# A change to a kernel

A Trainium2 kernel in raw Bass. Each change is traced through the code before it is run; then its result is given, and at the end why.

## The inputs

From the reference program:

~~~python
D_MODEL = 1024
BATCH = 1
SEQ = 1024
DEPTH = 2
CHUNK = 64
Q_BLOCK = 128
SB_HEADS = 4
SB_HEAD_DIM = 64
SB_WIDTH = SB_HEADS * SB_HEAD_DIM
SSM_HEADS = 8
SSM_HEAD_DIM = 64
SSM_WIDTH = SSM_HEADS * SSM_HEAD_DIM
SSM_GROUPS = 2
SSM_STATE = 64
SSM_CONV = 4
SSM_CONV_DIM = SSM_WIDTH + 2 * SSM_GROUPS * SSM_STATE
SC_WIDTH = 256
SC_CONV = 3
MIX_WIDTH = SB_WIDTH + SSM_WIDTH + SC_WIDTH
IN_SEGMENTS = (SB_WIDTH, SB_WIDTH, SB_WIDTH,
               SSM_WIDTH, SSM_CONV_DIM, SSM_HEADS,
               SC_WIDTH, SC_WIDTH, SC_WIDTH)
IN_WIDTH = sum(IN_SEGMENTS)
PEER_HEADS = 4
PEER_KEY_DIM = 256
PEER_NKEYS = 128
PEER_TOPK = 16
PEER_EXPERTS = PEER_NKEYS * PEER_NKEYS
TOKEN_BLOCK = 128
EPS = 1e-6
kernel_name = 'hybrid_stickbreak_ssd_shortconv_peer'
_drawn_inputs = setup_inputs
def setup_inputs(seed: int = 0) -> dict:
    key = jax.random.key(seed)
    ks = jax.random.split(key, 20)
    f32 = jnp.float32
    def nrm(k, shape, scale):
        return jax.random.normal(k, shape, f32) * scale
    dt = jnp.exp(jax.random.uniform(ks[6], (DEPTH, SSM_HEADS), f32, math.log(1e-3), math.log(1e-1)))
    return {
        'x': nrm(ks[0], (BATCH, SEQ, D_MODEL), 1.0),
        'norm1_w': 1.0 + nrm(ks[1], (DEPTH, D_MODEL), 0.05),
        'w_in': nrm(ks[2], (DEPTH, D_MODEL, IN_WIDTH), D_MODEL ** -0.5),
        'ssm_conv_w': nrm(ks[3], (DEPTH, SSM_CONV, SSM_CONV_DIM), SSM_CONV ** -0.5),
        'ssm_conv_b': nrm(ks[4], (DEPTH, SSM_CONV_DIM), 0.02),
        'ssm_dt_bias': dt + jnp.log(-jnp.expm1(-dt)),
        'ssm_A_log': jnp.log(jax.random.uniform(ks[7], (DEPTH, SSM_HEADS), f32, 1.0, 16.0)),
        'ssm_D': 1.0 + nrm(ks[8], (DEPTH, SSM_HEADS), 0.1),
        'ssm_norm_w': 1.0 + nrm(ks[9], (DEPTH, SSM_WIDTH), 0.05),
        'sc_conv_w': nrm(ks[10], (DEPTH, SC_CONV, SC_WIDTH), SC_CONV ** -0.5),
        'w_out': nrm(ks[11], (DEPTH, MIX_WIDTH, D_MODEL), MIX_WIDTH ** -0.5),
        'norm2_w': 1.0 + nrm(ks[12], (DEPTH, D_MODEL), 0.05),
        'peer_w_q': nrm(ks[13], (DEPTH, D_MODEL, PEER_HEADS * PEER_KEY_DIM), D_MODEL ** -0.5),
        'peer_sub_keys': nrm(ks[14], (DEPTH, 2, PEER_NKEYS, PEER_KEY_DIM // 2), (PEER_KEY_DIM // 2) ** -0.5),
        'peer_u': nrm(ks[15], (DEPTH, PEER_EXPERTS, D_MODEL), D_MODEL ** -0.5),
        'peer_v': nrm(ks[16], (DEPTH, PEER_EXPERTS, D_MODEL), 0.5),
        'final_norm_w': 1.0 + nrm(ks[17], (D_MODEL,), 0.05),
    }
def setup_inputs(seed=0):
    import zlib
    import numpy as np
    out = dict(_drawn_inputs(seed))
    spreads = {}
    factors = {}
    for name, (base, spread) in spreads.items():
        noise = np.random.default_rng([zlib.crc32(name.encode()), seed]).standard_normal(out[name].shape)
        drawn = base * np.exp(spread * noise) if base else spread * noise
        out[name] = jnp.asarray(drawn.astype(out[name].dtype))
    for name, factor in factors.items():
        out[name] = (out[name] * factor).astype(out[name].dtype)
    return out
~~~

## The kernel

This version passes the check below. Parts that the changes do not touch are left out, as marked.

~~~python
from contextlib import ExitStack
import concourse.bass as bass
from concourse import mybir
F32 = mybir.dt.float32
U32 = mybir.dt.uint32
ALU = mybir.AluOpType
ACT = mybir.ActivationFunctionType
AX = mybir.AxisListType.X
P = 128
D = 1024
KT = D // P
SEQ, DEPTH = 1024, 2
NB = SEQ // P
ITEMS = NB * DEPTH
IN_W = 2824
Q0, K0, V0, Z0, XBC0, DT0, SB0, SC0, SV0 = 0, 256, 512, 768, 1280, 2048, 2056, 2312, 2568
HD = 64
NH_SB, NH_SSM = 4, 8
NEXP = 16384
TOPK, PH = 16, 4
SLOTS = TOPK * PH
EPS = 1e-6
BIG = 1e30
WS = 2
CHUNKS = 2 * KT
# ... lines 26 to 33 stand in the diff
        def sb(name, shape, dt=F32):
            return ctx.enter_context(nc.sbuf_tensor(name, shape, dt))
        def ps(name, shape):
            return ctx.enter_context(nc.psum_tensor(name, shape, F32))
        def sem(name):
            return ctx.enter_context(nc.semaphore(name))
# ... lines 40 to 43 left out
        rows = sb("rows", [P, 24])
        n2row = sb("n2row", [P, D])
        fnrow = sb("fnrow", [P, D])
        ident = sb("ident", [P, P])
        tri = sb("tri", [P, P])
        cmr = sb("cmr", [P, SEQ])
        cst = sb("cst", [P, ITEMS, 3])
# ... lines 51 to 56 left out
        prod = sb("prod", [P, 2, 2 + P])
# ... lines 58 to 60 left out
        xbcT = sb("xbcT", [P, 6, P])
        cur = sb("cur", [P, 3])
        sm = sb("sm", [P, 16])
        dts = sb("dts", [P, 6, 8])
        cd = sb("cd", [P, 8])
        dec = sb("dec", [P, 8])
        negA = sb("negA", [P, 8])
        AR = [sb(f"ar{i}", [P, D]) for i in range(6)]
        cbm = AR[5][:, 0:256].rearrange("p (g l) -> p g l", g=2)
        btok = AR[5][:, 256:384]
        scb = AR[5][:, 384:640].rearrange("p (c t) -> p c t", c=2)
        zs = AR[4][:, 512:1024]
        t8 = sb("t8", [P, 8, TOPK])
        ti = sb("ti", [P, 8, TOPK], U32)
# ... lines 75 to 83 left out
        hP = sb("hP", [P, D])
        xP = sb("xP", [P, D])
        idxP = sb("idxP", [P, SLOTS], U32)
        gateP = sb("gateP", [P, SLOTS])
        dots = sb("dots", [P, SLOTS])
        gel = sb("gel", [P, SLOTS])
        wgt = sb("wgt", [P, SLOTS])
        uring = sb("uring", [P, RU, D])
        vring = sb("vring", [P, RV, D])
        diag = sb("diag", [P, RD, P])
        smP = sb("smP", [P, 4])
        pA = ps("pA", [P, D])
        pB = ps("pB", [P, D])
        pC = ps("pC", [P, 512])
        pD = ps("pD", [P, 512])
        acc = ps("acc", [P, D])
        s_boot = sem("s_boot")
        s_tri = sem("s_tri")
        s_const = sem("s_const")
        s_cst = sem("s_cst")
        s_stream = sem("s_stream")
        s_copy = sem("s_copy")
        s_out = sem("s_out")
        s_par = sem("s_par")
        s_win = [sem(f"s_win{k}") for k in range(KT)]
        s_wst = [sem(f"s_wst{k}") for k in range(WS)]
        s_wused = sem("s_wused")
        s_x = sem("s_x")
        s_hand = sem("s_hand")
        s_dve = sem("s_dve")
        s_act = sem("s_act")
        s_fence = sem("s_fence")
        s_ss1, s_xn, s_hTp, s_hTr = sem("s_ss1"), sem("s_xn"), sem("s_hTp"), sem("s_hTr")
        s_proj = sem("s_proj")
        s_hist, s_qk, s_xbc, s_v, s_ez, s_evd = (sem("s_hist"), sem("s_qk"), sem("s_xbc"), sem("s_v"),
                                                 sem("s_ez"), sem("s_evd"))
        s_cpre, s_cexp, s_cT = sem("s_cpre"), sem("s_cexp"), sem("s_cT")
        s_dtr, s_sp, s_a = sem("s_dtr"), sem("s_sp"), sem("s_a")
        s_xtok, s_acs, s_eacs, s_seg, s_L, s_tok = (sem("s_xtok"), sem("s_acs"), sem("s_eacs"), sem("s_seg"),
                                                    sem("s_L"), sem("s_tok"))
        s_G, s_ydg, s_st, s_ys, s_yn, s_ynT = (sem("s_G"), sem("s_ydg"), sem("s_st"), sem("s_ys"),
                                               sem("s_yn"), sem("s_ynT"))
        s_z, s_zm, s_lg, s_cum, s_w, s_wTp, s_wT, s_pv, s_yT = (
            sem("s_z"), sem("s_zm"), sem("s_lg"), sem("s_cum"), sem("s_w"), sem("s_wTp"), sem("s_wT"),
            sem("s_pv"), sem("s_yT"))
        s_ysb = sem("s_ysb")
        s_mix, s_x2, s_xn2, s_h2, s_h2Tp, s_h2T, s_q2T, s_sc = (
            sem("s_mix"), sem("s_x2"), sem("s_xn2"), sem("s_h2"), sem("s_h2Tp"), sem("s_h2T"),
            sem("s_q2T"), sem("s_sc"))
        s_gd, s_ge, s_route = sem("s_gd"), sem("s_ge"), sem("s_route")
        s_lu = [sem(f"s_lu{k}") for k in range(RU)]
# ... lines 135 to 140 stand in the diff
            def then(ins):
                count[0] += 1
                ins.then_inc(s, 1)
                eng.wait_ge(s, base + count[0])
            return then, count
# ... lines 146 to 149 left out
        def load_layer(sp, layer):
            if layer:
                sp.wait_ge(s_proj, 6 * NB)
            for k in range(KT):
                sp.dma_start(win[:, k, :], w_in[layer, :, k, :]).then_inc(s_win[k], 16)
            if layer:
                sp.wait_ge(s_route, NB)
            sp.dma_start(keysT[:, :, :], keys[layer]).then_inc(s_par, 16)
            sp.dma_start(pk[:, :], pk_in[layer]).then_inc(s_par, 16)
            sp.dma_start(rows[:, :], rows_in[layer:layer + 1, :].to_broadcast((P, 24))).then_inc(s_par, 16)
            sp.dma_start(n2row[:, :], norm2[layer:layer + 1, :].to_broadcast((P, D))).then_inc(s_par, 16)
        def mix_loads(sp, m, layer):
            if layer is None:
                sp.dma_start(xin[:, :], x[0:P, :]).then_inc(s_x, 16)
            else:
                if layer:
                    sp.wait_ge(s_stream, 16 * (m - NB + 1))
                    sp.sem_inc(s_fence, 1)
                sp.wait_ge(s_hand, m)
                sp.sem_inc(s_fence, 1)
                sp.dma_start(xin[:, :], stream[bass.ds(m * P, P), :]).then_inc(s_x, 16)
        def mix_weights(sp, m, first):
            for c in range(CHUNKS):
                if not (first and c < WS):
                    sp.wait_ge(s_wused, m * CHUNKS + c - WS + 1)
                    sp.sem_inc(s_fence, 1)
                if c < KT:
                    src = w_out[bass.ds((m // NB) * D + c * P, P), :]
                else:
                    src = w_q[bass.ds((m // NB) * D + (c - KT) * P, P), :]
                sp.dma_start(wst[:, c % WS, :], src).then_inc(s_wst[c % WS], 16)
# ... lines 181 to 190 stand in the diff
                then(act.activation(sm[:, col:col + 1], total, ACT.Ln, scale=1.0 / width, bias=eps[:, 0:1]))
                then(act.activation(sm[:, col:col + 1], sm[:, col:col + 1], ACT.Exp, scale=-0.5))
            act.wait_ge(s_x, 16 * m + 16)
# ... lines 194 to 199 stand in the diff
            act.activation(kT[:, :, bass.ds((m % NB) * P, P)], pC[:, 256:512].rearrange("p (c t) -> p c t", c=2),
                           ACT.Copy).then_inc(s_qk, 1)
            act.wait_ge(s_hist, m + 1)
            act.wait_ge(s_proj, 6 * m + 2)
            act.activation(pre[:, 0:4, 3:3 + P], pD[:, :].rearrange("p (c t) -> p c t", c=4),
                           ACT.Copy).then_inc(s_xbc, 1)
            act.wait_ge(s_proj, 6 * m + 3)
            act.activation(pre[:, 4:6, 3:3 + P], pB[:, 0:256].rearrange("p (c t) -> p c t", c=2),
# ... lines 208 to 256 stand in the diff
        def mix_pe(pe, m):
            pe.wait_ge(s_xn, m + 1)
            for k in range(KT):
                mm = pe.transpose(pA[:, k * P:(k + 1) * P], AR[0][:, k * P:(k + 1) * P], ident[:, :])
            mm.then_inc(s_hTp, 1)
# ... lines 262 to 283 stand in the diff
            pe.wait_ge(s_xbc, 3 * m + 3)
            pe.matmul(pD[:, 384:392], tri[:, :], dts[:, 3, :], start=True, stop=True)
            for h in range(NH_SSM):
# ... lines 287 to 292 stand in the diff
            for i in range(4):
                pe.transpose(pC[:, i * P:(i + 1) * P], xbcT[:, i, :], ident[:, :])
            pe.transpose(pD[:, 0:P], xbcT[:, 4, :], ident[:, :])
            for g in range(2):
                lo = g * HD
# ... lines 298 to 309 stand in the diff
                               AR[3][:, h * HD:(h + 1) * HD], start=True, stop=True)
            mm.then_inc(s_ydg, 1)
            def scores(h):
                c, lo = h // 2, HD * (h % 2)
                for j in range(2):
# ... lines 315 to 348 stand in the diff
            mm.then_inc(s_h2Tp, 1)
# ... lines 350 to 360 stand in the diff
                               start=True, stop=True)
            mm.then_inc(s_sc, 1)
        def mix_dve(dve, m):
            then, count = chain(dve, s_dve, m * DVE_STEPS)
            tt, ts, stt = dve.tensor_tensor, dve.tensor_scalar, dve.scalar_tensor_tensor
            then(ts(cur[:, :], cst[:, bass.ds(m, 1), :].rearrange("p a c -> p (a c)"), 1.0, None, ALU.mult))
            keep, qoff, first_expert = cur[:, 0:1], cur[:, 1:2], cur[:, 2:3]
            ts(state[:, :, :], state[:, :, :], keep, None, ALU.mult)
# ... lines 369 to 400 stand in the diff
            then(tt(s0, prod[:, :, 0:P], wide(sw[:, 0, :], P), ALU.mult))
# ... lines 402 to 419 stand in the diff
            dve.tensor_copy(btok[:, :], pD[:, 0:P])
            for g in range(2):
# ... lines 422 to 427 stand in the diff
            for g in range(2):
# ... lines 429 to 434 stand in the diff
            dve.wait_ge(s_eacs, m + 1)
            for g in range(2):
                lo = g * HD
                tt(state[lo:lo + HD, :, :], state[lo:lo + HD, :, :],
                   cd[lo:lo + HD, 4 * g:4 * g + 4, None].to_broadcast((HD, 4, HD)), ALU.mult)
            for g in range(2):
                ins = tt(h8(y)[:, 4 * g:4 * g + 4, :], (pB, pA)[g][:, 512:768].rearrange("p (h d) -> p h d", h=4),
                         wide(dts[:, 5, 4 * g:4 * g + 4], HD), ALU.mult)
            then(ins)
            for g in range(2):
                lo = g * HD
                ins = tt(state[lo:lo + HD, :, :], state[lo:lo + HD, :, :],
                         pC[lo:lo + HD, 256 * g:256 * g + 256].rearrange("p (h d) -> p h d", h=4), ALU.add)
# ... lines 448 to 479 stand in the diff
            sq = (P, PH, TOPK, TOPK)
            for h in range(PH):
                ins = tt(cand[:, h, :, :], t8[:, 2 * h, :, None].to_broadcast((P, TOPK, TOPK)),
                         t8[:, 2 * h + 1, None, :].to_broadcast((P, TOPK, TOPK)), ALU.add)
# ... lines 484 to 490 stand in the diff
            bpf = bp[:, :, :].rearrange("p h k -> p (h k)")
            ts(bab[:, 0, :], bpf, 4, None, ALU.logical_shift_right)
            then(ts(bab[:, 1, :], bpf, 15, None, ALU.bitwise_and))
            then(dve.tensor_copy(baf[:, :, :], bab[:, :, :]))
            hot = AR[3][:, :].rearrange("p (s i) -> p s i", s=SLOTS)
            for t in range(2):
                then(tt(hot, wide(baf[:, t, :], TOPK), iota16[:, None, :].to_broadcast((P, SLOTS, TOPK)),
                        ALU.is_equal))
                for h in range(PH):
                    part = hot[:, h * TOPK:(h + 1) * TOPK, :]
                    ins = tt(part, part, tf[:, 2 * h + t, None, :].to_broadcast((P, TOPK, TOPK)), ALU.mult)
                then(ins)
                then(dve.tensor_reduce(eid[:, t, :], hot, AX, ALU.add))
            then(stt(out=eid[:, 0, :], in0=eid[:, 0, :], scalar=float(P), in1=eid[:, 1, :], op0=ALU.mult, op1=ALU.add))
            ts(idxF[:, :], eid[:, 0, :], first_expert, None, ALU.add)
            dve.wait_ge(s_ge, m + 1)
            then(dve.tensor_reduce(gsum[:, 0, :], gateF[:, :, :], AX, ALU.add))
# ... lines 508 to 609 stand in the diff
            mix_loads(sp, 0, None)
            sp.dma_start(cst[:, :, :], cst_in[:, :, :]).then_inc(s_cst, 16)
            load_layer(sp, 0)
            sp.dma_start(fnrow[:, :], fnorm[0:1, :].to_broadcast((P, D))).then_inc(s_cst, 16)
            sp.wait_ge(s_boot, 6)
            sp.dma_start(stream[0:SEQ, :], x[:, :]).then_inc(s_copy, 16)
            sp.wait_ge(s_copy, 16)
            mix_weights(sp, 0, True)
            for layer in range(DEPTH):
                with sp.Fori(layer * NB, (layer + 1) * NB - 1) as n:
# ... lines 620 to 622 left out
                last = (layer + 1) * NB - 1
# ... lines 624 to 628 left out
            sp.wait_ge(s_stream, 16 * ITEMS)
            sp.wait_ge(s_out, 16 * ITEMS)
        @block.gpsimd
        def _(pool):
# ... lines 633 to 642 left out
            pool.iota(cmr[:, :], [[-1, SEQ]], base=0, channel_multiplier=1,
                      allow_small_or_imprecise_dtypes=True).then_inc(s_tri, 1)
            pool.wait_ge(s_tri, 1)
            pool.affine_select(out=ident[:, :], in_=ident[:, :], compare_op=ALU.not_equal, fill=1.0,
                               base=0, pattern=[[-1, P]], channel_multiplier=1)
            pool.affine_select(out=tri[:, :], in_=tri[:, :], compare_op=ALU.is_ge, fill=0.0,
                               base=0, pattern=[[1, P]], channel_multiplier=-1).then_inc(s_boot, 6)
            peer_pool(pool, 0, True)
            with pool.Fori(1, ITEMS) as n:
                peer_pool(pool, n, False)
        @block.vector
        def _(dve):
            dve.wait_ge(s_boot, 6)
# ... lines 656 to 693 stand in the diff
    from concourse import mybir
    from concourse.bass_utils import run_bass_kernel_spmd as run
    a = {k: np.asarray(v) for k, v in inputs.items()}
    def tiles(v):
        return v.reshape(DEPTH, -1, P).transpose(0, 2, 1)
    conv = a["ssm_conv_w"].reshape(DEPTH, 4, 6, P).transpose(0, 3, 1, 2).reshape(DEPTH, P, 24)
    short = a["sc_conv_w"].reshape(DEPTH, 3, 2, P).transpose(0, 3, 1, 2).reshape(DEPTH, P, 6)
    item = np.arange(ITEMS)
    cst = np.stack([item % NB != 0, (item % NB) * P * BIG, (item // NB) * NEXP], -1).astype(np.float32)
    arrays = {
# ... lines 704 to 708 left out
        "pk": np.concatenate([conv, tiles(a["ssm_conv_b"]), short, tiles(a["norm1_w"]),
# ... lines 710 to 721 left out
    stream = nc.dram_tensor("stream", ((ITEMS + NB) * P, D), F32, kind="Internal").ap()
# ... lines 723 to 726 left out
~~~

## The check

Each version is built for the chip and then run in the instruction-level simulator with its race detector on. The run must end, and the outputs must be finite and agree with the reference within bounds. A version can fail by a data race, a semaphore race, a deadlock, NaN or inf, wrong values, a read of memory that it has not written, or a refusal by the build. The simulator fills memory that was never written with NaN and refuses most reads of bytes that still belong to an earlier tile.

## Change 1, to the kernel above

~~~diff
--- before.py
+++ after.py
@@ -26,8 +26,10 @@
 RU, RV, RD = 2, 4, 4
 GRP = 8
 NG = SLOTS // GRP
+VD = RV - 1
+NVD, NVP = SLOTS // RV, SLOTS // RV * (RV - 1)
 CW, CB, SCW, N1, SNW, PKW = 0, 24, 30, 36, 44, 48
-DVE_STEPS = 57
+DVE_STEPS = 58
 ACT_STEPS = 19
 def build(nc, x, w_in, w_out, w_q, keys, pk_in, rows_in, norm2, fnorm, cst_in, peer_u, peer_v, stream, out):
     with ExitStack() as ctx:
@@ -135,6 +137,7 @@
         s_lv = [sem(f"s_lv{k}") for k in range(RV)]
         s_free = sem("s_free")
         s_dot, s_gel, s_wgt, s_diag, s_vused = sem("s_dot"), sem("s_gel"), sem("s_wgt"), sem("s_diag"), sem("s_vused")
+        s_vdve = sem("s_vdve")
         s_xo, s_fr, s_fin = sem("s_xo"), sem("s_fr"), sem("s_fin")
         def chain(eng, s, base):
             count = [0]
@@ -181,10 +184,10 @@
         def peer_stores(sp, n):
             sp.wait_ge(s_xo, n + 1)
             sp.sem_inc(s_fence, 1)
-            sp.dma_start(stream[bass.ds((n + NB) * P, P), :], xP[:, :]).then_inc(s_stream, 16)
+            sp.dma_start(stream[bass.ds((n + NB) * P, P), :], xo).then_inc(s_stream, 16)
             sp.wait_ge(s_fin, n + 1)
             sp.sem_inc(s_fence, 1)
-            sp.dma_start(out[bass.ds((n % NB) * P, P), :], hP[:, :]).then_inc(s_out, 16)
+            sp.dma_start(out[bass.ds((n % NB) * P, P), :], fin).then_inc(s_out, 16)
         def mix_act(act, m):
             then, count = chain(act, s_act, m * ACT_STEPS)
             def root(col, total, width):
@@ -194,6 +197,7 @@
             then(act.activation(AR[0][:, :], xin[:, :], ACT.Square, accum_out=sm[:, 0:1]))
             root(1, sm[:, 0:1], D)
             act.activation(AR[0][:, :], xin[:, :], ACT.Copy, scale=sm[:, 1:2]).then_inc(s_xn, 1)
+            yield 0
             act.wait_ge(s_proj, 6 * m + 1)
             act.activation(qT[:, :, :], pC[:, 0:256].rearrange("p (c t) -> p c t", c=2), ACT.Copy,
                            scale=HD ** -0.5).then_inc(s_qk, 1)
@@ -208,49 +212,66 @@
                            ACT.Copy).then_inc(s_xbc, 1)
             act.activation(prod[:, :, 2:2 + P], pB[:, 256:512].rearrange("p (c t) -> p c t", c=2),
                            ACT.Copy).then_inc(s_xbc, 1)
+            act.wait_ge(s_cpre, m + 1)
+            act.activation(AR[1][:, 0:768], AR[0][:, 0:768], ACT.Exp, scale=-1.0).then_inc(s_cexp, 1)
+            yield 7
             act.wait_ge(s_proj, 6 * m + 5)
             act.activation(dts[:, 0, :], pA[:, 256:264], ACT.Copy)
             act.sem_inc(s_fence, 1)
             act.activation(vc[:, bass.ds(m % NB, 1), :].rearrange("p a c -> p (a c)"), pA[:, 0:256],
                            ACT.Copy).then_inc(s_v, 1)
-            act.wait_ge(s_proj, 6 * m + 6)
-            act.activation(zs[:, :], pA[:, 512:1024], ACT.Exp, scale=-1.0).then_inc(s_ez, 1)
             act.wait_ge(s_dtr, m + 1)
             then(act.activation(dts[:, 1, :], dts[:, 0, :], ACT.Abs))
             then(act.activation(dts[:, 1, :], dts[:, 1, :], ACT.Exp, scale=-1.0))
             act.activation(negA[:, :], rows[:, 8:16], ACT.Exp)
             act.activation(dts[:, 1, :], dts[:, 1, :], ACT.Ln, bias=1.0).then_inc(s_sp, 1)
-            act.wait_ge(s_cpre, m + 1)
-            act.activation(AR[1][:, 0:768], AR[0][:, 0:768], ACT.Exp, scale=-1.0).then_inc(s_cexp, 1)
+            yield 11
+            act.wait_ge(s_proj, 6 * m + 6)
+            act.activation(zs[:, :], pA[:, 512:1024], ACT.Exp, scale=-1.0).then_inc(s_ez, 1)
+            yield 13
             act.wait_ge(s_seg, m + 1)
             act.activation(dts[:, 5, :], dts[:, 4, :], ACT.Exp)
             act.activation(cd[:, :], cd[:, :], ACT.Exp).then_inc(s_eacs, 1)
             act.activation(AR[2][:, :], AR[2][:, :], ACT.Exp).then_inc(s_L, 1)
+            yield 16
             act.wait_ge(s_ys, m + 1)
             then(act.activation(AR[1][:, 0:512], AR[0][:, 0:512], ACT.Square, accum_out=sm[:, 2:3]))
             root(3, sm[:, 2:3], 512)
             act.activation(AR[0][:, 0:512], AR[0][:, 0:512], ACT.Copy, scale=sm[:, 3:4]).then_inc(s_yn, 1)
-            for h in range(NH_SB):
+            def log_part(h):
                 zm, lg = AR[h % 2], AR[2 + h % 2]
                 act.wait_ge(s_zm, NH_SB * m + h + 1)
                 then(act.activation(lg[:, :], zm[:, :], ACT.Abs))
                 then(act.activation(lg[:, :], lg[:, :], ACT.Exp, scale=-1.0))
                 act.activation(lg[:, :], lg[:, :], ACT.Ln, bias=1.0).then_inc(s_lg, 1)
+            yield 18
+            log_part(0)
+            for h in range(NH_SB):
+                yield 18 + 3 * h
                 act.wait_ge(s_cum, NH_SB * m + h + 1)
-                act.activation(zm[:, :], zm[:, :], ACT.Exp).then_inc(s_w, 1)
+                act.activation(AR[h % 2][:, :], AR[h % 2][:, :], ACT.Exp).then_inc(s_w, 1)
+                yield 19 + 3 * h
+                if h + 1 < NH_SB:
+                    log_part(h + 1)
+                yield 20 + 3 * h
                 act.wait_ge(s_wTp, NH_SB * m + h + 1)
                 act.activation(AR[5][:, :], pB[:, :], ACT.Copy).then_inc(s_wT, 1)
+            yield 29
             act.wait_ge(s_pv, NH_SB * (m + 1))
             act.activation(hT[:, 0:2, :], pC[:, 0:256].rearrange("p (c t) -> p c t", c=2),
                            ACT.Copy).then_inc(s_ysb, 1)
+            yield 37
             act.wait_ge(s_x2, m + 1)
             then(act.activation(AR[0][:, :], xin[:, :], ACT.Square, accum_out=sm[:, 4:5]))
             root(5, sm[:, 4:5], D)
             act.activation(AR[0][:, :], xin[:, :], ACT.Copy, scale=sm[:, 5:6]).then_inc(s_xn2, 1)
+            yield 38
             act.wait_ge(s_h2Tp, m + 1)
             act.activation(hT[:, :, :], pB[:, :].rearrange("p (c t) -> p c t", c=KT), ACT.Copy).then_inc(s_h2T, 1)
+            yield 47
             act.wait_ge(s_wused, CHUNKS * m + CHUNKS)
             act.activation(AR[2][:, :], pA[:, :], ACT.Copy).then_inc(s_q2T, 1)
+            yield SLOTS
             act.wait_ge(s_gd, m + 1)
             act.activation(gateF[:, :, :], gateF[:, :, :], ACT.Exp).then_inc(s_ge, 1)
             assert count[0] == ACT_STEPS, count
@@ -262,22 +283,25 @@
             pe.wait_ge(s_hTr, m + 1)
             for k in range(KT):
                 pe.wait_ge(s_win[k], 16 * (m // NB) + 16)
-            def tiles(bank, cols):
+            def tiles(bank, cols, row=0):
                 for i, c0 in enumerate(cols):
+                    yield row + i if row else 0
                     for k in range(KT):
                         mm = pe.matmul(bank[:, i * P:(i + 1) * P], wcols(k, c0), hT[:, k, :],
                                        start=(k == 0), stop=(k == KT - 1))
                 mm.then_inc(s_proj, 1)
-            tiles(pC[:, :], [Q0, Q0 + P, K0, K0 + P])
-            tiles(pD[:, :], [XBC0 + P * i for i in range(4)])
-            tiles(pB[:, 0:512], [XBC0 + 4 * P, XBC0 + 5 * P, SC0, SC0 + P])
-            tiles(pB[:, 512:1024], [SB0, SB0 + P, SV0, SV0 + P])
-            for c0, width, at in ((V0, 256, 0), (DT0, 8, 256), (Z0, 512, 512)):
+            yield from tiles(pC[:, :], [Q0, Q0 + P, K0, K0 + P])
+            yield from tiles(pD[:, :], [XBC0 + P * i for i in range(4)])
+            yield from tiles(pB[:, 0:512], [XBC0 + 4 * P, XBC0 + 5 * P, SC0, SC0 + P])
+            yield from tiles(pB[:, 512:1024], [SB0, SB0 + P, SV0, SV0 + P], 1)
+            for c0, width, at, row in ((V0, 256, 0, 4), (DT0, 8, 256, 6), (Z0, 512, 512, 6)):
                 for k in range(KT):
+                    yield row + width * k // 1024
                     mm = pe.matmul(pA[:, at:at + width], hT[:, k, :], win[:, k, c0:c0 + width],
                                    start=(k == 0), stop=(k == KT - 1))
                 if c0 != V0:
                     mm.then_inc(s_proj, 1)
+            yield 11
             pe.wait_ge(s_a, m + 1)
             pe.wait_ge(s_v, m + 1)
             pe.wait_ge(s_evd, m + 1)
@@ -287,6 +311,7 @@
                 mm = pe.matmul(pA[:, h * P:(h + 1) * P], dts[:, 3, h:h + 1].to_broadcast((P, P)), tri[:, :],
                                start=True, stop=True)
             mm.then_inc(s_acs, 1)
+            yield 12
             pe.wait_ge(s_cT, m + 1)
             pe.wait_ge(s_seg, m + 1)
             pe.wait_ge(s_qk, 2 * m + 2)
@@ -298,12 +323,14 @@
                 mm = pe.matmul((pD, pA)[g][:, P:2 * P], xbcT[lo:lo + HD, 4, :], xbcT[lo:lo + HD, 5, :],
                                start=True, stop=True)
             mm.then_inc(s_xtok, 1)
+            yield 13
             pe.wait_ge(s_tok, m + 1)
             for g in range(2):
                 lo = g * HD
                 pe.matmul((pB, pA)[g][:, 512:768], xbcT[lo:lo + HD, 5, :],
                           state[lo:lo + HD, :, :].rearrange("p h d -> p (h d)"), start=True, stop=True)
             pe.matmul(pC[:, :], btok[:, :], AR[4][:, 0:512], start=True, stop=True).then_inc(s_ydg, 1)
+            yield 14
             pe.wait_ge(s_G, m + 1)
             for h in range(NH_SSM):
                 mm = pe.matmul(pB[:, h * HD:(h + 1) * HD], AR[2][:, h * P:(h + 1) * P],
@@ -315,34 +342,42 @@
                     mm = pe.matmul(pA[:, j * 512:(j + 1) * 512], qT[lo:lo + HD, c, :],
                                    kT[lo:lo + HD, c, j * 512:(j + 1) * 512], start=True, stop=True)
                 mm.then_inc(s_z, 1)
+            yield 15
             pe.wait_ge(s_st, m + 1)
             scores(0)
+            yield 17
             pe.wait_ge(s_yn, m + 1)
             for i in range(4):
                 mm = pe.transpose(pD[:, i * P:(i + 1) * P], AR[0][:, i * P:(i + 1) * P], ident[:, :])
             mm.then_inc(s_ynT, 1)
             for h in range(NH_SB):
                 c, lo = h // 2, HD * (h % 2)
+                yield 17 + 3 * h
                 if h + 1 < NH_SB:
                     pe.wait_ge(s_zm, NH_SB * m + h + 1)
                     scores(h + 1)
+                yield 18 + 3 * h
                 pe.wait_ge(s_w, NH_SB * m + h + 1)
                 for j in range(NB):
                     mm = pe.transpose(pB[:, j * P:(j + 1) * P], AR[h % 2][:, j * P:(j + 1) * P], ident[:, :])
                 mm.then_inc(s_wTp, 1)
+                yield 19 + 3 * h
                 pe.wait_ge(s_wT, NH_SB * m + h + 1)
                 for j in range(NB):
                     mm = pe.matmul(pC[lo:lo + HD, c * P:(c + 1) * P], vc[:, j, h * HD:(h + 1) * HD],
                                    AR[5][:, j * P:(j + 1) * P], start=(j == 0), stop=(j == NB - 1))
                 mm.then_inc(s_pv, 1)
+            yield 28
             pe.wait_ge(s_ysb, m + 1)
             pe.wait_ge(s_yT, m + 1)
             for c in range(KT):
+                yield 28 + c
                 pe.wait_ge(s_wst[c % WS], 16 * (m * (CHUNKS // WS) + c // WS + 1))
                 for j in range(2):
                     mm = pe.matmul(pA[:, j * 512:(j + 1) * 512], hT[:, c, :],
                                    wst[:, c % WS, j * 512:(j + 1) * 512], start=(c == 0), stop=(c == KT - 1))
                 mm.then_inc(s_wused, 1)
+            yield 37
             pe.wait_ge(s_h2, m + 1)
             for k in range(KT):
                 mm = pe.transpose(pB[:, k * P:(k + 1) * P], AR[1][:, k * P:(k + 1) * P], ident[:, :])
@@ -350,11 +385,13 @@
             pe.wait_ge(s_h2T, m + 1)
             for j in range(KT):
                 c = KT + j
+                yield 38 + j
                 pe.wait_ge(s_wst[c % WS], 16 * (m * (CHUNKS // WS) + c // WS + 1))
                 for k in range(KT):
                     mm = pe.matmul(pA[:, j * P:(j + 1) * P], wst[:, c % WS, k * P:(k + 1) * P], hT[:, k, :],
                                    start=(k == 0), stop=(k == KT - 1))
                 mm.then_inc(s_wused, 1)
+            yield 47
             pe.wait_ge(s_q2T, m + 1)
             for j in range(KT):
                 mm = pe.matmul(pB[:, j * P:(j + 1) * P], AR[2][:, j * P:(j + 1) * P], keysT[:, j % 2, :],
@@ -369,32 +406,35 @@
             ts(prod[:, :, 0:2], prod[:, :, P:P + 2], keep, None, ALU.mult)
             ts(pre[:, :, 0:3], pre[:, :, P:P + 3], keep, None, ALU.mult).then_inc(s_hist, 1)
             dve.wait_ge(s_par, 64 * (m // NB) + 64)
+            yield 2
             dve.wait_ge(s_hTp, m + 1)
             tt(hT[:, :, :], pA[:, :].rearrange("p (c t) -> p c t", c=KT), wide(pk[:, N1:N1 + KT], P),
                ALU.mult).then_inc(s_hTr, 1)
-            dve.wait_ge(s_xbc, 3 * m + 3)
-            dve.wait_ge(s_proj, 6 * m + 4)
-            dve.tensor_copy(scb[:, :, :], pB[:, 512:768].rearrange("p (c t) -> p c t", c=2))
-            tt(prod[:, :, 2:2 + P], prod[:, :, 2:2 + P], pB[:, 768:1024].rearrange("p (c t) -> p c t", c=2),
-               ALU.mult)
-            dve.wait_ge(s_v, m + 1)
-            tt(dts[:, 0, :], dts[:, 0, :], rows[:, 0:8], ALU.add).then_inc(s_dtr, 1)
-            dve.wait_ge(s_ez, m + 1)
-            then(ts(zs[:, :], zs[:, :], 1.0, None, ALU.add))
-            then(dve.reciprocal(zs[:, :], zs[:, :]))
-            tt(zs[:, :], zs[:, :], pA[:, 512:1024], ALU.mult).then_inc(s_evd, 1)
-            dve.wait_ge(s_sp, m + 1)
-            then(stt(out=dts[:, 2, :], in0=dts[:, 0, :], scalar=0.0, in1=dts[:, 1, :], op0=ALU.max, op1=ALU.add))
-            stt(out=dts[:, 3, :], in0=dts[:, 2, :], scalar=-1.0, in1=negA[:, :], op0=ALU.mult,
-                op1=ALU.mult).then_inc(s_a, 1)
             c0 = AR[0][:, 0:768].rearrange("p (c t) -> p c t", c=6)
             c1 = AR[1][:, 0:768].rearrange("p (c t) -> p c t", c=6)
             cw = pk[:, CW:CW + 24].rearrange("p (j c) -> p j c", j=4)
+            yield 9
+            dve.wait_ge(s_xbc, 3 * m + 3)
             then(tt(c0, pre[:, :, 0:P], wide(cw[:, 0, :], P), ALU.mult))
             for j in range(1, 4):
                 then(tt(c1, pre[:, :, j:j + P], wide(cw[:, j, :], P), ALU.mult))
                 then(tt(c0, c0, c1, ALU.add))
+                yield 9 + j
             tt(c0, c0, wide(pk[:, CB:CB + 6], P), ALU.add).then_inc(s_cpre, 1)
+            yield 13
+            dve.wait_ge(s_proj, 6 * m + 4)
+            dve.tensor_copy(scb[:, :, :], pB[:, 512:768].rearrange("p (c t) -> p c t", c=2))
+            then(tt(prod[:, :, 2:2 + P], prod[:, :, 2:2 + P], pB[:, 768:1024].rearrange("p (c t) -> p c t", c=2),
+                    ALU.mult))
+            yield 14
+            dve.wait_ge(s_cexp, m + 1)
+            then(ts(c1, c1, 1.0, None, ALU.add))
+            then(dve.reciprocal(c1, c1))
+            yield 15
+            tt(xbcT[:, :, :], c0, c1, ALU.mult).then_inc(s_cT, 1)
+            yield 16
+            dve.wait_ge(s_v, m + 1)
+            tt(dts[:, 0, :], dts[:, 0, :], rows[:, 0:8], ALU.add).then_inc(s_dtr, 1)
             s0 = AR[4][:, 0:256].rearrange("p (c t) -> p c t", c=2)
             s1 = AR[4][:, 256:512].rearrange("p (c t) -> p c t", c=2)
             sw = pk[:, SCW:SCW + 6].rearrange("p (j c) -> p j c", j=3)
@@ -402,18 +442,25 @@
             for j in range(1, 3):
                 then(tt(s1, prod[:, :, j:j + P], wide(sw[:, j, :], P), ALU.mult))
                 then(tt(s0, s0, s1, ALU.add))
-            dve.wait_ge(s_proj, 6 * m + 6)
+            yield 17
+            dve.wait_ge(s_sp, m + 1)
+            then(stt(out=dts[:, 2, :], in0=dts[:, 0, :], scalar=0.0, in1=dts[:, 1, :], op0=ALU.max, op1=ALU.add))
+            stt(out=dts[:, 3, :], in0=dts[:, 2, :], scalar=-1.0, in1=negA[:, :], op0=ALU.mult,
+                op1=ALU.mult).then_inc(s_a, 1)
+            yield 19
+            dve.wait_ge(s_ez, m + 1)
+            then(ts(zs[:, :], zs[:, :], 1.0, None, ALU.add))
+            then(dve.reciprocal(zs[:, :], zs[:, :]))
+            tt(zs[:, :], zs[:, :], pA[:, 512:1024], ALU.mult).then_inc(s_evd, 1)
             then(tt(hT[:, 6:8, :], s0, scb[:, :, :], ALU.mult))
-            dve.wait_ge(s_cexp, m + 1)
-            then(ts(c1, c1, 1.0, None, ALU.add))
-            then(dve.reciprocal(c1, c1))
-            tt(xbcT[:, :, :], c0, c1, ALU.mult).then_inc(s_cT, 1)
+            yield 20
             dve.wait_ge(s_acs, m + 1)
             dve.tensor_copy(cd[:, :], pA[:, P - 1:D:P])
             then(dve.tensor_copy(dts[:, 4, :], pD[:, 384:392]))
             L = AR[2][:, :].rearrange("p (h l) -> p h l", h=NH_SSM)
             then(tt(L, pA[:, :].rearrange("p (h l) -> p h l", h=NH_SSM), wide(dts[:, 4, :], P), ALU.subtract))
             ts(AR[2][:, :], AR[2][:, :], 0.0, None, ALU.min).then_inc(s_seg, 1)
+            yield 22
             xt, xd, xdd = AR[3][:, 512:1024], AR[3][:, 0:512], AR[4][:, 0:512]
             h8 = lambda ap: ap.rearrange("p (h d) -> p h d", h=NH_SSM)
             dve.wait_ge(s_xtok, m + 1)
@@ -422,6 +469,7 @@
                 tt(cbm[:, g, :], (pD, pA)[g][:, P:2 * P], tri[:, :], ALU.mult)
             then(dve.tensor_copy(xt, pC[:, :]))
             then(tt(h8(xd), h8(xt), wide(dts[:, 2, :], HD), ALU.mult))
+            yield 22
             dve.wait_ge(s_L, m + 1)
             then(dve.tensor_copy(dec[:, :], AR[2][:, P - 1:D:P]))
             tt(h8(xdd), h8(xd), wide(dec[:, :], HD), ALU.mult).then_inc(s_tok, 1)
@@ -429,6 +477,7 @@
                 half = L[:, 4 * g:4 * g + 4, :]
                 ins = tt(half, half, cbm[:, g:g + 1, :].to_broadcast((P, 4, P)), ALU.mult)
             ins.then_inc(s_G, 1)
+            yield 23
             y = AR[0][:, 0:512]
             tmp = AR[1][:, 0:512]
             dve.wait_ge(s_ydg, 2 * m + 1)
@@ -448,32 +497,44 @@
             ins.then_inc(s_st, 1)
             then(tt(h8(tmp), h8(xt), wide(rows[:, 16:24], HD), ALU.mult))
             then(tt(y, y, tmp, ALU.add))
+            yield 24
             dve.wait_ge(s_ydg, 2 * m + 2)
             then(tt(y, y, pB[:, 0:512], ALU.add))
             tt(y, y, zs[:, :], ALU.mult).then_inc(s_ys, 1)
+            def masked(h):
+                dve.wait_ge(s_z, NH_SB * m + h + 1)
+                if h >= 2:
+                    dve.wait_ge(s_wTp, NH_SB * m + h - 1)
+                stt(out=AR[h % 2][:, :], in0=cmr[:, :], scalar=qoff, in1=pA[:, :], op0=ALU.add,
+                    op1=ALU.min).then_inc(s_zm, 1)
+            yield 26
             dve.wait_ge(s_ynT, m + 1)
             tt(hT[:, 2:6, :], pD[:, :].rearrange("p (c t) -> p c t", c=4), wide(pk[:, SNW:SNW + 4], P),
                ALU.mult).then_inc(s_yT, 1)
+            masked(0)
             for h in range(NH_SB):
                 zm, lg, cum = AR[h % 2], AR[2 + h % 2], AR[4]
-                dve.wait_ge(s_z, NH_SB * m + h + 1)
-                if h >= 2:
-                    dve.wait_ge(s_wTp, NH_SB * m + h - 1)
-                stt(out=zm[:, :], in0=cmr[:, :], scalar=qoff, in1=pA[:, :], op0=ALU.add,
-                    op1=ALU.min).then_inc(s_zm, 1)
+                yield 27 + 3 * h
                 dve.wait_ge(s_lg, NH_SB * m + h + 1)
                 then(stt(out=lg[:, :], in0=zm[:, :], scalar=0.0, in1=lg[:, :], op0=ALU.max, op1=ALU.add))
+                yield 28 + 3 * h
                 then(dve.tensor_tensor_scan(cum[:, ::-1], lg[:, ::-1], lg[:, ::-1], 0.0, ALU.add, ALU.bypass))
                 tt(zm[:, :], zm[:, :], cum[:, :], ALU.subtract).then_inc(s_cum, 1)
+                yield 29 + 3 * h
+                if h + 1 < NH_SB:
+                    masked(h + 1)
+            yield 45
             dve.wait_ge(s_wused, CHUNKS * m + KT)
             tt(xin[:, :], xin[:, :], pA[:, :], ALU.add).then_inc(s_x2, 1)
+            yield 46
             dve.wait_ge(s_xn2, m + 1)
             tt(AR[1][:, :], AR[0][:, :], n2row[:, :], ALU.mult).then_inc(s_h2, 1)
+            yield 56
             dve.wait_ge(s_sc, m + 1)
             dve.sem_inc(s_fence, 1)
             pl = [pB[:, j * P:(j + 1) * P] for j in range(8)]
             wk = [AR[3][:, j * P:(j + 1) * P] for j in range(8)]
-            top16(dve, then, pl, wk, [t8[:, j, :] for j in range(8)], [ti[:, j, :] for j in range(8)])
+            yield from top16(57, dve, then, pl, wk, [t8[:, j, :] for j in range(8)], [ti[:, j, :] for j in range(8)])
             then(dve.tensor_copy(tf[:, :, :], ti[:, :, :]))
             ht = t8[:, :, :].rearrange("p (h t) k -> p h t k", t=2)
             cand = AR[4][:, :].rearrange("p (h i j) -> p h i j", h=PH, i=TOPK)
@@ -484,7 +545,7 @@
             then(ins)
             dve.sem_inc(s_fence, 1)
             n2 = TOPK * TOPK
-            top16(dve, then, [AR[4][:, h * n2:(h + 1) * n2] for h in range(PH)],
+            yield from top16(SLOTS, dve, then, [AR[4][:, h * n2:(h + 1) * n2] for h in range(PH)],
                   [AR[5][:, h * n2:(h + 1) * n2] for h in range(PH)],
                   [bv[:, h, :] for h in range(PH)], [bp[:, h, :] for h in range(PH)])
             tt(gateF[:, :, :], bv[:, :, :], bv[:, :, 0:1].to_broadcast((P, PH, TOPK)), ALU.subtract).then_inc(s_gd, 1)
@@ -508,102 +569,132 @@
             then(dve.reciprocal(gsum[:, 1, :], gsum[:, 0, :]))
             tt(gateF[:, :, :], gateF[:, :, :], wide(gsum[:, 1, :], TOPK), ALU.mult).then_inc(s_route, 1)
             assert count[0] == DVE_STEPS, count
-        def top16(dve, then, src, work, vals, idxs):
+        def top16(row, dve, then, src, work, vals, idxs):
             def fenced(ins):
                 then(ins)
                 dve.sem_inc(s_fence, 1)
             for s, v in zip(src, vals):
                 ins = dve.max(v[:, 0:8], s)
             fenced(ins)
+            yield row + 1
             for s, w, v, i in zip(src, work, vals, idxs):
                 dve.max_index(i[:, 0:8], v[:, 0:8], s)
                 ins = dve.match_replace(w, v[:, 0:8], s, -3.0e38)
             fenced(ins)
+            yield row + 2
             for w, v in zip(work, vals):
                 ins = dve.max(v[:, 8:16], w)
             fenced(ins)
+            yield row + 3
             for w, v, i in zip(work, vals, idxs):
                 ins = dve.max_index(i[:, 8:16], v[:, 8:16], w)
             then(ins)
+        def pe_rows(k):
+            return k // RV * (RV - 1) + k % RV
+        def gather(pool, ring, slot, table, k, landed):
+            pool.indirect_dma_start(ring[:, slot, :], None, table[:, :],
+                                    bass.IndirectOffsetOnAxis(idxP[:, k:k + 1], 0)).then_inc(landed[slot], 16)
         def peer_pool(pool, n, first):
             pool.wait_ge(s_hand, n + 1)
             pool.sem_inc(s_free, 1)
-            for g in range(NG + 1):
-                for i in range(GRP):
-                    if g < NG:
-                        k = GRP * g + i
-                        if not (first and k < RU):
-                            pool.wait_ge(s_dot, SLOTS * n + k - RU + 1)
-                            pool.sem_inc(s_free, 1)
-                        pool.indirect_dma_start(uring[:, k % RU, :], None, peer_u[:, :],
-                                                bass.IndirectOffsetOnAxis(idxP[:, k:k + 1], 0)).then_inc(
-                                                    s_lu[k % RU], 16)
-                    if g >= 1:
-                        k = GRP * (g - 1) + i
-                        if not (first and k < RV):
-                            pool.wait_ge(s_vused, SLOTS * n + k - RV + 1)
-                            pool.sem_inc(s_free, 1)
-                        pool.indirect_dma_start(vring[:, k % RV, :], None, peer_v[:, :],
-                                                bass.IndirectOffsetOnAxis(idxP[:, k:k + 1], 0)).then_inc(
-                                                    s_lv[k % RV], 16)
+            for step in range(SLOTS + GRP):
+                k = step
+                if k < SLOTS:
+                    if not (first and k < RU):
+                        pool.wait_ge(s_dot, SLOTS * n + k - RU + 1)
+                        pool.sem_inc(s_free, 1)
+                    gather(pool, uring, k % RU, peer_u, k, s_lu)
+                k = step - GRP
+                if k >= 0:
+                    if not first and k == 0:
+                        pool.wait_ge(s_out, 16 * n)
+                        pool.wait_ge(s_stream, 16 * n)
+                        pool.sem_inc(s_free, 1)
+                    elif k % RV == VD and not (first and k < RV):
+                        pool.wait_ge(s_vdve, NVD * n + k // RV)
+                        pool.sem_inc(s_free, 1)
+                    elif k >= RV:
+                        pool.wait_ge(s_vused, NVP * n + pe_rows(k - RV) + 1)
+                        pool.sem_inc(s_free, 1)
+                    gather(pool, vring, k % RV, peer_v, k, s_lv)
         def hand_over(dve, n, first):
             dve.wait_ge(s_route, n + 1)
-            if not first:
-                dve.wait_ge(s_stream, 16 * n)
-                dve.wait_ge(s_out, 16 * n)
-                dve.wait_ge(s_vused, SLOTS * n)
             dve.tensor_copy(idxP[:, :], idxF[:, :])
             dve.tensor_copy(gateP[:, :], gateF[:, :, :].rearrange("p h k -> p (h k)"))
             dve.tensor_copy(xP[:, :], xin[:, :])
             dve.tensor_copy(hP[:, :], AR[1][:, :]).then_inc(s_hand, 1)
             dve.wait_ge(s_hand, n + 1)
+        def v_landed(eng, n, k):
+            eng.wait_ge(s_lv[k % RV], 16 * (n * (SLOTS // RV) + k // RV + 1))
         def weights_dve(dve, n, g):
             s = slice(GRP * g, GRP * (g + 1))
             dve.wait_ge(s_gel, NG * n + g + 1)
             dve.tensor_tensor(wgt[:, s], gel[:, s], gateP[:, s], ALU.mult).then_inc(s_wgt, 1)
-        def dot_dve(dve, n, k):
-            dve.wait_ge(s_lu[k % RU], 16 * (n * (SLOTS // RU) + k // RU + 1))
-            u = uring[:, k % RU, :]
-            dve.tensor_tensor_reduce(u, u, hP[:, :], 1.0, 0.0, ALU.mult, ALU.add,
-                                     dots[:, k:k + 1]).then_inc(s_dot, 1)
-        def back_dve(dve, n):
-            for k in range(SLOTS):
-                dot_dve(dve, n, k)
-                if k >= GRP and k % GRP == 1:
-                    weights_dve(dve, n, k // GRP - 1)
-            weights_dve(dve, n, NG - 1)
-            finish_dve(dve, n)
-        def gelu_act(act, n, g):
-            s = slice(GRP * g, GRP * (g + 1))
-            act.wait_ge(s_dot, SLOTS * n + GRP * (g + 1))
-            act.activation(gel[:, s], dots[:, s], ACT.Gelu).then_inc(s_gel, 1)
-        def diag_act(act, n, g, first):
-            act.wait_ge(s_wgt, NG * n + g + 1)
-            for k in range(GRP * g, GRP * (g + 1)):
-                if not (first and k < RD):
-                    act.wait_ge(s_vused, SLOTS * n + k - RD + 1)
-                act.activation(diag[:, k % RD, :], ident[:, :], ACT.Copy, scale=wgt[:, k:k + 1]).then_inc(s_diag, 1)
-        def sum_pe(pe, n, g):
-            for k in range(GRP * g, GRP * (g + 1)):
-                pe.wait_ge(s_diag, SLOTS * n + k + 1)
-                pe.wait_ge(s_lv[k % RV], 16 * (n * (SLOTS // RV) + k // RV + 1))
+        def back_dve(dve, n, k):
+            if k < SLOTS:
+                dve.wait_ge(s_lu[k % RU], 16 * (n * (SLOTS // RU) + k // RU + 1))
+                u = uring[:, k % RU, :]
+                dve.tensor_tensor_reduce(u, u, hP[:, :], 1.0, 0.0, ALU.mult, ALU.add,
+                                         dots[:, k:k + 1]).then_inc(s_dot, 1)
+            v = k - GRP - 1
+            if v >= 0 and v % GRP == 0:
+                weights_dve(dve, n, v // GRP)
+            if v >= 0 and v % RV == VD:
+                v_landed(dve, n, v)
+                dve.wait_ge(s_wgt, NG * n + v // GRP + 1)
+                if v >= RV:
+                    dve.wait_ge(s_vdve, NVD * n + v // RV)
+                dve.scalar_tensor_tensor(out=xP[:, :], in0=vring[:, VD, :], scalar=wgt[:, v:v + 1], in1=xP[:, :],
+                                         op0=ALU.mult, op1=ALU.add).then_inc(s_vdve, 1)
+        def back_act(act, n, k, first):
+            g = k // GRP
+            if k % GRP == 0:
+                s = slice(GRP * g, GRP * (g + 1))
+                act.wait_ge(s_dot, SLOTS * n + GRP * (g + 1))
+                act.activation(gel[:, s], dots[:, s], ACT.Gelu).then_inc(s_gel, 1)
+            if k % RV != VD:
+                r = pe_rows(k)
+                act.wait_ge(s_wgt, NG * n + g + 1)
+                if not (first and r < RD):
+                    act.wait_ge(s_vused, NVP * n + r - RD + 1)
+                act.activation(diag[:, r % RD, :], ident[:, :], ACT.Copy, scale=wgt[:, k:k + 1]).then_inc(s_diag, 1)
+        def back_pe(pe, n, k):
+            if k % RV != VD:
+                r = pe_rows(k)
+                pe.wait_ge(s_diag, NVP * n + r + 1)
+                v_landed(pe, n, k)
                 for j in range(2):
-                    mm = pe.matmul(acc[:, j * 512:(j + 1) * 512], diag[:, k % RD, :],
-                                   vring[:, k % RV, j * 512:(j + 1) * 512], start=(k == 0), stop=(k == SLOTS - 1))
+                    mm = pe.matmul(acc[:, j * 512:(j + 1) * 512], diag[:, r % RD, :],
+                                   vring[:, k % RV, j * 512:(j + 1) * 512], start=(r == 0), stop=(r == NVP - 1))
                 mm.then_inc(s_vused, 1)
+        xo, fin = vring[:, 0, :], vring[:, 1, :]
         def finish_dve(dve, n):
-            dve.wait_ge(s_vused, SLOTS * (n + 1))
-            dve.tensor_tensor(xP[:, :], xP[:, :], acc[:, :], ALU.add).then_inc(s_xo, 1)
+            dve.wait_ge(s_vused, NVP * (n + 1))
+            dve.wait_ge(s_vdve, NVD * (n + 1))
+            dve.tensor_tensor(xo, xP[:, :], acc[:, :], ALU.add).then_inc(s_xo, 1)
+        def norm_dve(dve, n):
             dve.wait_ge(s_fr, 3 * n + 3)
-            dve.scalar_tensor_tensor(out=hP[:, :], in0=xP[:, :], scalar=smP[:, 1:2], in1=fnrow[:, :],
+            dve.scalar_tensor_tensor(out=fin, in0=xo, scalar=smP[:, 1:2], in1=fnrow[:, :],
                                      op0=ALU.mult, op1=ALU.mult).then_inc(s_fin, 1)
         def finish_act(act, n):
             act.wait_ge(s_xo, n + 1)
-            act.activation(hP[:, :], xP[:, :], ACT.Square, accum_out=smP[:, 0:1]).then_inc(s_fr, 1)
+            act.activation(fin, xo, ACT.Square, accum_out=smP[:, 0:1]).then_inc(s_fr, 1)
             act.wait_ge(s_fr, 3 * n + 1)
             act.activation(smP[:, 1:2], smP[:, 0:1], ACT.Ln, scale=1.0 / D, bias=eps[:, 0:1]).then_inc(s_fr, 1)
             act.wait_ge(s_fr, 3 * n + 2)
             act.activation(smP[:, 1:2], smP[:, 1:2], ACT.Exp, scale=-0.5).then_inc(s_fr, 1)
+        def alone(front):
+            for _ in front:
+                pass
+        def weave(front, back, rows):
+            k = 0
+            for row in front:
+                while k < min(row, rows):
+                    back(k)
+                    k += 1
+            while k < rows:
+                back(k)
+                k += 1
         block = ctx.enter_context(nc.Block())
         @block.sync
         def _(sp):
@@ -656,38 +747,39 @@
             dve.tensor_scalar(cmr[:, :], cmr[:, :], -0.5, BIG, ALU.add, ALU.mult).then_inc(s_const, 1)
             dve.wait_ge(s_const, 1)
             dve.wait_ge(s_cst, 32)
-            mix_dve(dve, 0)
+            last = SLOTS + GRP + 1
+            alone(mix_dve(dve, 0))
             hand_over(dve, 0, True)
-            with dve.Fori(0, ITEMS - 1) as n:
-                back_dve(dve, n)
-                mix_dve(dve, n + 1)
+            weave(mix_dve(dve, 1), lambda k: back_dve(dve, 0, k), last)
+            finish_dve(dve, 0)
+            hand_over(dve, 1, False)
+            norm_dve(dve, 0)
+            with dve.Fori(1, ITEMS - 1) as n:
+                weave(mix_dve(dve, n + 1), lambda k: back_dve(dve, n, k), last)
+                finish_dve(dve, n)
                 hand_over(dve, n + 1, False)
-            back_dve(dve, ITEMS - 1)
+                norm_dve(dve, n)
+            weave((), lambda k: back_dve(dve, ITEMS - 1, k), last)
+            finish_dve(dve, ITEMS - 1)
+            norm_dve(dve, ITEMS - 1)
         @block.scalar
         def _(act):
-            def back(n, first):
-                for g in range(NG):
-                    gelu_act(act, n, g)
-                    diag_act(act, n, g, first)
+            act.wait_ge(s_boot, 6)
+            alone(mix_act(act, 0))
+            weave(mix_act(act, 1), lambda k: back_act(act, 0, k, True), SLOTS)
+            finish_act(act, 0)
+            with act.Fori(1, ITEMS - 1) as n:
+                weave(mix_act(act, n + 1), lambda k: back_act(act, n, k, False), SLOTS)
                 finish_act(act, n)
-            act.wait_ge(s_boot, 6)
-            mix_act(act, 0)
-            back(0, True)
-            mix_act(act, 1)
-            with act.Fori(1, ITEMS - 1) as n:
-                back(n, False)
-                mix_act(act, n + 1)
-            back(ITEMS - 1, False)
+            weave((), lambda k: back_act(act, ITEMS - 1, k, False), SLOTS)
+            finish_act(act, ITEMS - 1)
         @block.tensor
         def _(pe):
             pe.wait_ge(s_boot, 6)
-            mix_pe(pe, 0)
+            alone(mix_pe(pe, 0))
             with pe.Fori(0, ITEMS - 1) as n:
-                for g in range(NG):
-                    sum_pe(pe, n, g)
-                mix_pe(pe, n + 1)
-            for g in range(NG):
-                sum_pe(pe, ITEMS - 1, g)
+                weave(mix_pe(pe, n + 1), lambda k: back_pe(pe, n, k), SLOTS)
+            weave((), lambda k: back_pe(pe, ITEMS - 1, k), SLOTS)
 def kernel(**inputs):
     import numpy as np
     import concourse.bacc as bacc
~~~

### Trace

1. Hunks in order.
- Constants: VD=3, NVD=16, NVP=48, `DVE_STEPS` 57 to 58.
- New semaphore `s_vdve`.
- `peer_stores`: sources become `xo` (vring slot 0) and `fin` (vring slot 1).
- `mix_act`: becomes a generator with yields. The `s_cpre`/`s_cexp` pair moves ahead of the first yield above 0, `s_ez` moves later, and `log_part` is split out.
- `mix_pe`: yields only, with `tiles` as a sub-generator.
- `mix_dve`: yields; conv before dt and z work; `prod` multiply wrapped in `then`; `masked(h+1)` issued after `s_cum`.
- `top16`: yields.
- Pool: `gather`, with new waits for vring slots.
- `hand_over`: drops its waits on `s_stream`, `s_out` and `s_vused`.
- Back work: one slot per call. Slot 3 of vring is accumulated into `xP` on Vector; slots 0 to 2 go through `diag` and `acc`.
- `finish_dve` and `norm_dve` are separated; `weave` and `alone` drive the generators.

2. `DVE_STEPS`. The only net added `then` is the one around the `prod` multiply; the other moved lines keep theirs. 57+1=58, so the assert holds. ACT keeps 19.

3. Are the new slot formulas consistent? `pe_rows`: k=0,1,2 give 0,1,2; k=4 gives 3; k=62 gives 47. `stop=(r == NVP - 1)` therefore falls on k=62, the last PE slot. `r % RD` with 48 rows is a multiple of 4, so diag slots line up between items. Pool k=4 waits `s_vused` 48n+1, the use of k=0. Pool k=7 waits `s_vdve` 16n+1, the use of v=3. Pool k=3 of a later item waits 16n, the previous item's last. These match.

4. Can vring slots 0 and 1 be overwritten while they are stored? Pool for item n at k=0 waits `s_out` 16n and `s_stream` 16n. Gathers into slots 1 and 2 follow on the same queue. The stream store for item n-1 follows `s_xo`, which follows `s_vused` 48n, so slot 2 is free as well. Closed by those two waits.

5. `hand_over` without its old waits. `idxP` is read by gathers; `finish_dve` waits `s_vused` 48(n+1) and `s_vdve` 16(n+1), and all u dots were issued after their landings, so every gather has landed. `hP` and `gateP` now have Vector readers only. `xP` is no longer a store source. No overwrite is exposed.

6. Operands of the new accumulate: `vring[:, VD, :]` and `xP` are SBUF from partition 0, and the scalar is `wgt[:, v:v + 1]`. Both tensors start in one quadrant, which avoids the two-quadrant hang that the Trainium skill describes for VectorE. Each read of `xP` after the first waits `s_vdve` 16n+v//4, so the running sum is ordered. `wgt` is covered by the `s_wgt` wait.

7. Item 0 alone: `alone` ignores rows. ACT sends `s_xbc`, then waits `s_cpre`. Vector waits `s_xbc` 3, does the conv and sends `s_cpre`; ACT sends `s_cexp`, then the V/dt evacuations and `s_v`. Vector meanwhile waits `s_proj` 4 and `s_cexp`, sends `s_cT`, then waits `s_v`. PE needs nothing further until `s_a`, `s_v` and `s_evd`. There is no cycle, and hand_over(0) is reached.

8. Now the first weave, mix m=1 with back n=0. Do front and back orders agree across engines? `weave` issues back(k) for k below the yielded row, then resumes the front.
Vector: `yield 2` issues back 0 and 1. `yield 9` issues back 2 to 8, which are dots only: at k=8, v=-1. The front then waits `s_xbc` 6 and does the first taps. After j=1 comes `yield 9 + j` = 10, so back(9) is issued before the conv can continue.

9. back_dve(0, 9): it does dot 9, then `v = k - GRP - 1` = 0 and `v % GRP == 0`, so `weights_dve(dve, 0, 0)` runs `dve.wait_ge(s_gel, 1)`. Who increments `s_gel`? Only back_act with `k % GRP == 0`; for n=0, g=0 that is back_act(0).

10. When does ACT issue back_act(0)? After `alone(mix_act(act, 0))`, `weave(mix_act(act, 1), ...)` starts. The first yield is `yield 0`, where `k < min(0, 64)` is false, so nothing is issued. The front continues through `s_proj` 7, `s_qk`, `s_hist` 2, and `s_xbc` 4 to 6. Next comes `act.wait_ge(s_cpre, m + 1)`, a wait for 2, then the exp with `s_cexp`, and only then `yield 7`, which would issue back_act 0 to 6. The printed lines and hunks show no other yield in between.

11. Who brings `s_cpre` to 2? Only the bias add in mix_dve(1), `tt(c0, c0, wide(pk[:, CB:CB + 6], P), ALU.add).then_inc(s_cpre, 1)`. It stands after the loop, hence after yields 10, 11 and 12, and thus behind back_dve(0, 9) on Vector's in-order queue.
The cycle: Vector waits `s_gel` 1 from ACT's back_act(0). That instruction stands behind ACT's wait for `s_cpre` 2, and that increment stands behind Vector's wait for `s_gel` 1.

12. Can anything break it? `s_gel` is untouched by item 0's mix, so it is 0. `s_cpre` is 1 after mix 0. Neither semaphore has another incrementer in the printed code. Both streams are FIFO, and a semaphore wait on a stream holds later instructions back. PE cannot help: its back(0) waits `s_diag` 1 from ACT, also behind the same point. The order of SP's left-out lines 620 to 622 does not matter to this pair. The loop closes on every schedule.

13. Does a race come earlier, in item 0 or the first part of the weave? The moved `zs` exp writes AR[4] columns 512 to 1023, while `s0`/`s1` use 0 to 511. `scb` is in AR[5]. The `pB` reads precede `s_evd`, on which PE waits before reusing pB. The write of `hT[:, 6:8, :]` follows `s_ez`, hence `s_proj` 6. `masked(h + 1)` waits `s_z`; for h+1=2 it also waits `s_wTp` of head 0, so AR[0] is free. `log_part(2)` writes AR[2] after `s_zm` of head 2, which Vector issues after its reads of AR[2] for head 0. `pA` scores(h+1) waits `s_zm`. Nothing earlier turns up.

14. Weighing: slot arithmetic, stores and accumulation hold. The mutual wait between `s_gel` and `s_cpre` in the first weave is certain and is met before any output beyond item 0's mix. The forecast is a hang, with Vector stopped at `s_gel` 1 and ACT at `s_cpre` 2.

Verdict before the run: it deadlocks (chance of passing: 4 in 100).

### Result

The version deadlocked.

~~~text
DeadlockException: Deadlock detected!
simulate(): machine quiescent with 15 timeline(s) still parked — deadlock:
  Core 0: DVE waits for ACT, ACT waits for DVE.
  The program has branches, so an instruction said to be still to come may never run.
  Core 0: DVE is stuck at I-2287 (TensorTensor, kernel.py:632): s_gel (Sem182) is 0 and must be >= 1. ACT I-3915 (Activati
~~~

## Trying a fix

Steps 9 to 11 found it: DVE's s_gel 0, needing 1, is back_dve(0, 9); ACT's half is cut. ACT must yield before s_cpre. The same slip: back_dve 33 needs s_gel 4 from back_act 24, which follows ACT's s_cum 3 wait; raise that yield.

~~~diff
--- before.py
+++ after.py
@@ -213,7 +213,7 @@
             act.activation(prod[:, :, 2:2 + P], pB[:, 256:512].rearrange("p (c t) -> p c t", c=2),
                            ACT.Copy).then_inc(s_xbc, 1)
+            yield 7
             act.wait_ge(s_cpre, m + 1)
             act.activation(AR[1][:, 0:768], AR[0][:, 0:768], ACT.Exp, scale=-1.0).then_inc(s_cexp, 1)
-            yield 7
             act.wait_ge(s_proj, 6 * m + 5)
             act.activation(dts[:, 0, :], pA[:, 256:264], ACT.Copy)
@@ -248,5 +248,5 @@
             log_part(0)
             for h in range(NH_SB):
-                yield 18 + 3 * h
+                yield 19 + 3 * h
                 act.wait_ge(s_cum, NH_SB * m + h + 1)
                 act.activation(AR[h % 2][:, :], AR[h % 2][:, :], ACT.Exp).then_inc(s_w, 1)
~~~

ACT's back_act(0) now needs only dots 0 to 7, which Vector issues after yields 2 and 9, so s_gel 1 precedes s_cpre 2. For head 2, yield 25 puts back_act(24) before the s_cum wait. Other printed rows leave an order for PE and Pool. No count changes. The risk is SP's left-out order: stores placed before mix_weights would hang the weave, and races hidden so far may show. Chance of passing: 70 in 100.

The patched version failed with a data race.

~~~text
RaceCondition: Single-core race (core 0)
WRITE(xP) without proper synchronization with prior op READ(xP) which is DVE instruction #474, but this WRITE is only synchronized with DVE instructions through #473.
Prior Instruction I-2713 : DVE TensorTensor wait:S[s_vdve]>=16 out=[dt.float32@vring_set:[[4096, 128], [1, 1024]]] in=[dt.float32@xP_set:[[1024, 128], [1, 1024]], dt.float32@acc_set:[[1024, 128], [1, 1024]]] op=AluOpType.add  update:S[s_xo]++1
Current Instruction I-2717 : DVE TensorCopy out=[dt.float32@xP_set:[[1024, 128], [1, 1024]]] in=[dt.float32@xin_set:[[1024, 128], [1, 1024]]] 
~~~

### A second try, on top of the first

The run shows the mutual wait of the first try gone; an error it hid now appears. DVE's current instruction I-2717, the TensorCopy from xin to xP in hand_over, is synchronized only through DVE #473. The prior instruction I-2713, #474, is finish_dve's add, which reads xP and writes vring; it increments s_xo, and Vector never waits for that. Before change 1, hand_over waited s_stream 16 * n and s_out 16 * n, which followed s_xo. Change 1 moved those waits to Pool, and finish_dve now stands directly before hand_over. Its own s_vused and s_vdve waits precede the read, so they cannot cover it. A repair can wait for s_xo n before hand_over(n) copies. Inside hand_over one line covers both calls after the first. The other hand_over destinations already have their readers covered by s_gel, s_wgt, s_vused and s_vdve.

~~~diff
--- before.py
+++ after.py
@@ -620,4 +620,6 @@
         def hand_over(dve, n, first):
             dve.wait_ge(s_route, n + 1)
+            if not first:
+                dve.wait_ge(s_xo, n)
             dve.tensor_copy(idxP[:, :], idxF[:, :])
             dve.tensor_copy(gateP[:, :], gateF[:, :, :].rearrange("p h k -> p (h k)"))
~~~

finish_dve(n - 1) brings s_xo to n, and its next increment comes only after this wait, so the count is exact and cannot hang: the add stands before it on the same queue. The xP copy then follows the read. What remains is risk from the later weave, loop and left-out SP lines, where another uncovered overwrite may still show; the printed readers of vring, wgt and smP appear covered. Chance of passing: 77 in 100.

The patched version passed the check.

The pass confirms the three hunks together; the second yield change was not run alone, and the patched version was not run on a chip. The last patch cures the race. The `s_xo` wait also holds the `idxP` and `gateP` copies, which do not touch `xP`. In the first try, only the Gelu of `back_act(0)` needs no more than dots 0 to 7: its `diag` copy also waits `s_wgt` 1, which `back_dve(0, 9)` sends after `s_gel` 1. The wait called "s_cum 3" is the third of its mix, a count of 7 for m=1. "Vector never waits for that" holds before the copies only: `norm_dve` later waits `s_fr`, which follows ACT's `s_xo` wait.

## Why change 1 failed

Each engine waited for an instruction that stood later on the other's queue, and the Trainium skill's PSUM page gives ScalarE and VectorE strict FIFO queues. Before the change, `back` and `mix` were whole blocks, so no mix wait stood inside a back pass. A chip would hang too.

The race has another rule: the check does not take queue order on Vector as completion, so overwriting there needs a wait or an explicit drain that covers the read.

The trace in hindsight. Steps 9 to 12 decided the deadlock and hold. The second cycle, at head 2, was not traced: step 8 asked whether the two orders agree, and the trace stopped at the first place where they do not. Step 5's "No overwrite is exposed" is false: `finish_dve` reads `xP`, and `hand_over` overwrote it with no wait on that read. The failing version never reached that point; the first try did, and the patched version adds `dve.wait_ge(s_xo, n)`. Step 12 set left-out lines 620 to 622 aside soundly, since this pair needs nothing from SP.

To carry over. When two dependent streams are interleaved by row numbers on several in-order engines, check at each cross-engine front wait that the waiting engine has already issued every back slot that the signalling engine needs before its increment.
